# A change to a kernel

A Trainium2 kernel in raw Bass. Each change is traced through the code before it is run; then its result is given, and at the end why.

## The inputs

From the reference program:

~~~python
D_MODEL = 1024
BATCH = 1
SEQ = 1024
DEPTH = 1
DEC_BATCH = 8
DEC_SEQ = 4
PAST_LEN = 1024
PAGE_SIZE = 128
HEAD_DIM = 64
NSA_HEADS = 8
NSA_GROUPS = 2
NSA_HPG = NSA_HEADS // NSA_GROUPS
RET_HEADS = 4
RET_DK = 64
RET_DV = 64
MEM_HEADS = 4
N_MEM = 256
CMP_BLK = 32
CMP_STRIDE = 16
CMP_HID = 256
SLC_BLK = 64
N_SEL = 16
WINDOW = 512
Q_BLK = 128
RET_CHUNK = 128
N_EXPERTS = 32
TOP_K = 4
D_FF = 1024
SWIGLU_LIMIT = 7.0
SWIGLU_ALPHA = 1.702
MOE_BLK = 128
EPS = 1e-6
NEG = -1e30
BIG = 1e9
ROPE_BASE = 10000.0
SLC_RATIO = SLC_BLK // CMP_STRIDE
CMP_OVL = CMP_BLK // CMP_STRIDE - 1
NSA_Q_COLS = NSA_HEADS * HEAD_DIM
NSA_KV_COLS = 2 * NSA_GROUPS * HEAD_DIM
NSA_GATE_COLS = 3 * NSA_HEADS
RET_QK_COLS = RET_HEADS * RET_DK
RET_V_COLS = RET_HEADS * RET_DV
MEM_Q_COLS = MEM_HEADS * HEAD_DIM
SPLIT_SIZES = (NSA_Q_COLS, NSA_KV_COLS, NSA_KV_COLS, NSA_KV_COLS, NSA_GATE_COLS,
               RET_QK_COLS, RET_QK_COLS, RET_V_COLS, RET_V_COLS, MEM_Q_COLS)
~~~

The reference program's inputs, by name, type and shape:

~~~text
x_prompt: float32 [1, 1024, 1024]
x_sample: float32 [8, 4, 1024]
mem_prompt: float32 [1, 256, 1024]
cache_cmp_kv: float32 [1, 80, 128, 2, 2, 64]
cache_slc_kv: float32 [1, 80, 128, 2, 2, 64]
cache_win_kv: float32 [1, 8, 512, 2, 2, 64]
state_ret: float32 [1, 8, 4, 64, 64]
cache_mem_kv: float32 [1, 8, 256, 2, 4, 64]
page_table: int32 [8, 8]
norm1_g: float32 [1, 1024]
w_in: float32 [1, 1024, 2584]
q_norm_g: float32 [1, 64]
k_norm_cmp_g: float32 [1, 64]
k_norm_slc_g: float32 [1, 64]
k_norm_win_g: float32 [1, 64]
cmp_pe_k: float32 [1, 32, 64]
cmp_w1_k: float32 [1, 2048, 256]
cmp_w2_k: float32 [1, 256, 64]
cmp_pe_v: float32 [1, 32, 64]
cmp_w1_v: float32 [1, 2048, 256]
cmp_w2_v: float32 [1, 256, 64]
ret_norm_g: float32 [1, 64]
mem_norm_g: float32 [1, 1024]
w_mem_kv: float32 [1, 1024, 512]
mem_q_norm_g: float32 [1, 64]
mem_k_norm_g: float32 [1, 64]
w_out: float32 [1, 1024, 1024]
norm2_g: float32 [1, 1024]
w_router: float32 [1, 1024, 32]
b_router: float32 [1, 32]
w_up: float32 [1, 32, 1024, 2048]
b_up: float32 [1, 32, 2048]
w_down: float32 [1, 32, 1024, 1024]
b_down: float32 [1, 32, 1024]
~~~

## The kernel

This version passes the check below. Parts that the changes do not touch are left out, as marked.

~~~python
import concourse.bass as bass
from concourse import mybir
from contextlib import ExitStack
ALU = mybir.AluOpType
ACT = mybir.ActivationFunctionType
AX = mybir.AxisListType
F32 = mybir.dt.float32
BF16 = mybir.dt.bfloat16
I32 = mybir.dt.int32
P = 128
D = 1024
KC = D // P
S = 1024
PT = S // P
DB, QS = 8, 4
# ... lines 16 to 19 left out
G, HPG = 2, 4
# ... lines 21 to 28 left out
PAGES, PAGE = 8, 128
# ... lines 30 to 32 left out
NE, TOPK, FF = 32, 4, 1024
# ... lines 34 to 39 left out
NOB = max(min((T * TOPK - n) // OB, n * OB_MAX) for n in range(1, NE + 1))
# ... lines 41 to 79 left out
    for pair in range(2):
# ... lines 81 to 153 left out
def load_prompt(k, eng, r, semaphore):
    prompt = k.o["cmp_p"].rearrange("l b (t m r) k g d -> (l b m) t r (k g) d", m=P, r=2)
    rows_of = k.hid.rearrange("p (t a x) -> p t a x", t=4, a=4)
    for jt in range(4):
        eng.dma_start(rows_of[:, jt].rearrange("p a (r d) -> p r a d", r=2)[:, r], prompt[:, jt, r]).then_inc(semaphore[0], 16)
def phase_project(nc, k):
# ... lines 160 to 166 left out
    with ExitStack() as ctx:
        sb = lambda n, s, d=F32: ctx.enter_context(nc.sbuf_tensor(n, s, d))
        ps = lambda n, s, d=F32: ctx.enter_context(nc.psum_tensor(n, s, d))
# ... lines 170 to 217 left out
        def _(sp):
# ... lines 219 to 291 left out
        def _(pool):
# ... lines 293 to 312 left out
        def _(pe):
# ... lines 314 to 436 left out
        def _(act):
# ... lines 438 to 445 left out
            def evict_z(t):
# ... lines 447 to 451 left out
                for n, (c0, cn) in enumerate(slices(t)):
# ... lines 453 to 462 left out
                    nc.scalar.copy(zz[:R, c0:c0 + cn], zp[s % 2][:R, :cn]).then_inc(s_zev, 1)
# ... lines 464 to 470 left out
            def evict_sample():
# ... lines 472 to 478 left out
                for n in range(4):
                    nc.scalar.copy(zz[:SR, 512 * n:512 * n + 512], zp[0][32 * n:32 * n + 32, :]).then_inc(s_zev, 1)
# ... lines 481 to 503 left out
            def evict_post(t, step):
# ... lines 505 to 507 left out
                if step == 2:
                    act.wait_ge(s_pt, g + 1)
                    if t >= NT:
                        nc.scalar.copy(k.mkT[:, :, (t - NT) * P:(t - NT + 1) * P], pt[g % 2][:, 0:2, :]).then_inc(s_ptev, 1)
# ... lines 512 to 518 left out
                if step == 3 and t < NT:
                    act.wait_ge(s_pt, g + 3)
                    nc.scalar.copy(k.rT[:, 0:4, :R], pt[g % 2][:, :, :R]).then_inc(s_ptev, 1)
                    act.wait_ge(s_pt, g + 4)
                    nc.scalar.copy(k.rT[:, 4:6, :R], pt[(g + 1) % 2][:, 0:2, :R]).then_inc(s_ptev, 1)
# ... lines 524 to 537 left out
        def _(dve):
# ... lines 539 to 601 left out
            def retention(t):
# ... lines 603 to 606 left out
                for pair in range(2):
                    for a in range(2):
                        own = slice(64 * a, 64 * a + 64)
                        state = Rbd[pair][own, own]
                        ins = nc.vector.scalar_tensor_tensor(out=state, in0=state, scalar=C[own, at["decay"]][:, pair:pair + 1],
                                                             in1=oR[own, 256 + 64 * pair:320 + 64 * pair], op0=ALU.mult, op1=ALU.add)
# ... lines 613 to 635 left out
def phase_compress(nc, k):
    i, o, at, C, B = k.i, k.o, k.at, k.C, k.B
    SEQ = [("T", 0, 0), ("T", 0, 1), ("M", 0, 0), ("M", 0, 1), ("T", 1, 0), ("S", 0, 0), ("T", 1, 1), ("N", 0, 0),
           ("S", 0, 1), ("M", 1, 0), ("T", 2, 0), ("S", 1, 0), ("M", 1, 1), ("T", 2, 1), ("N", 1, 0), ("S", 1, 1),
           ("M", 2, 0), ("S", 2, 0), ("M", 2, 1), ("N", 2, 0), ("S", 2, 1)]
    with ExitStack() as ctx:
        sb = lambda n, s, d=F32: ctx.enter_context(nc.sbuf_tensor(n, s, d))
        ps = lambda n, s, d=F32: ctx.enter_context(nc.psum_tensor(n, s, d))
        sem = k.sem
        xT = [sb(f"x2T{j}", [P, 4, G, 512]) for j in range(2)]
# ... lines 646 to 671 left out
        s_t, s_te = sem("pairs_transposed"), [sem("pairs_evicted_dve"), sem("pairs_evicted_act")]
# ... lines 673 to 686 left out
        for op, gi, kv in SEQ:
            if op == "T":
                first_t[gi, kv] = nt_
                nt_ += SRC[gi][1] * G
            if op == "M":
# ... lines 692 to 695 left out
        nT = lambda gi: SRC[gi][1] * G
# ... lines 697 to 699 left out
        def _(sp):
# ... lines 701 to 709 left out
            for j, n in enumerate(("k", "v")):
# ... lines 711 to 718 left out
        def _(pool):
# ... lines 720 to 724 left out
        def _(act):
# ... lines 726 to 728 left out
            for op, gi, kv in SEQ:
                nb = SRC[gi][1]
                if op == "T":
                    for m in range(nT(gi)):
                        n = first_t[gi, kv] + m
                        if n % 2 == 1:
# ... lines 735 to 741 left out
                            nc.scalar.copy(by_phase(xT[kv][:, m // G, m % G, :]), in_order(tp[n % 3])).then_inc(s_te[1], 1)
# ... lines 743 to 749 left out
                if op == "M":
# ... lines 751 to 773 left out
        def _(pe):
            ident = C[:, at["ident"]]
            def retention():
# ... lines 777 to 779 left out
                for e in range(2):
                    pe.wait_ge(s_te[e], done_by(3, e))
# ... lines 782 to 798 left out
            for op, gi, kv in SEQ:
                b0, nb = SRC[gi]
                if op == "T":
# ... lines 802 to 808 left out
                    for m in range(nT(gi)):
                        n = first_t[gi, kv] + m
                        if n >= 3:
                            for e in range(2):
                                pe.wait_ge(s_te[e], done_by(n - 2, e))
                        for jt in range(4):
                            if gi != 1:
                                mm = nc.tensor.transpose(tp[n % 3][:, jt, :], x2_of[gi][m // G][:, jt, kv * G + m % G, :], ident)
                                continue
                            for r in range(2):
                                c0 = 256 * r + 64 * (kv * G + m % G)
                                mm = nc.tensor.matmul(tp[n % 3][64 * r:64 * r + 64, jt, :], k.x2_rows[m // G][:, jt, c0:c0 + 64], ident,
                                                      start=True, stop=True)
                        mm.then_inc(s_t, 1)
                if op == "M":
# ... lines 824 to 834 left out
                    for e in range(2):
                        pe.wait_ge(s_te[e], done_by(n_t, e))
                    for hh in range(2):
# ... lines 838 to 845 left out
                        if gi == 0 and hh == 0:
                            pe.wait_ge(s_bp, kv + 1)
                            for part in range(2):
                                mm = nc.tensor.matmul(bp[:, HID * kv + part:HID * kv + part + 1], sq_r[:, part * P:part * P + P], share[:],
# ... lines 850 to 853 left out
                if op == "S":
# ... lines 855 to 857 left out
                    h4 = lambda hh: hid[:, kv, hh, :nb * 126].rearrange("p (b g n) -> p g b n", g=G, n=NCMP)
                    if kv == 0:
# ... lines 860 to 862 left out
                        for g in range(G):
# ... lines 864 to 867 left out
                    else:
                        if gi >= 1:
                            pe.wait_ge(s_vc, gi)
                        for b in range(nb):
                            for g in range(G):
                                for hh in range(2):
                                    mm = nc.tensor.matmul(vcp[:NCMP, (b * G + g) * HD:(b * G + g + 1) * HD],
# ... lines 875 to 883 left out
        def _(dve):
# ... lines 885 to 906 left out
            def turned(gi, kv):
                for m in range(nT(gi)):
                    n = first_t[gi, kv] + m
                    if n % 2 == 0:
# ... lines 911 to 915 left out
                        nc.vector.tensor_copy(by_phase(xT[kv][:, m // G, m % G, :]), in_order(tp[n % 3])).then_inc(s_te[0], 1)
# ... lines 917 to 949 left out
            for op, gi, kv in SEQ:
# ... lines 951 to 954 left out
                if (op, gi, kv) == ("M", 2, 0):
                    normalise()
                if op == "T":
                    turned(gi, kv)
                if op == "M" and gi == 0:
# ... lines 960 to 981 left out
def phase_prompt(nc, k):
    i, o, at, C, B = k.i, k.o, k.at, k.C, k.B
    wide = lambda x: UNITS[x][1] >= 4 and UNITS[x][0] in ("L", "W")
    win = lambda qt: list(range(max(0, qt - 4), qt + 1))
    UNITS = []
    for qt in range(PT):
        UNITS.append(("C", qt, 0))
        for c in range(HPG):
            for kind in ("L", "W"):
                UNITS.append((kind, qt, c))
# ... lines 992 to 997 stand in the diff
            if not 0 <= y < len(UNITS) or x - y != (1 if UNITS[y][1] >= 4 else 2):
                continue
            kind, qt, c = UNITS[y]
            if kind in ("C", "M"):
                parts = [[0], [1]]
            else:
                tiles = list(enumerate(range(qt + 1) if kind == "L" else win(qt)))
                parts = [tiles[n:n + 2] for n in range(0, len(tiles), 2)]
            pending += [(y, part) for part in parts]
        room = DUE[UNITS[x][0]] if x < len(UNITS) and UNITS[x][1] >= 4 else len(pending)
        AT.append(list(range(len(STEPS), len(STEPS) + min(room, len(pending)))))
# ... lines 1009 to 1016 stand in the diff
        ex_by.append(n)
    banks = lambda x: (0, 1) if wide(x) else (x % 2,)
    with ExitStack() as ctx:
        sb = lambda n, s, d=F32: ctx.enter_context(nc.sbuf_tensor(n, s, d))
        ps = lambda n, s, d=F32: ctx.enter_context(nc.psum_tensor(n, s, d))
        sem = k.sem
        identb, causb, winb = sb("ident_b", [P, P], BF16), sb("causal_b", [P, P], BF16), sb("winlow_b", [P, P], BF16)
        cmpb = sb("cmpmask_b", [P, PT, NCMP], BF16)
        kcz = sb("kc_by_group", [P, 2 * NCMP])
        Pb = [sb(f"P{j}", [P, G, 1664]) for j in range(2)]
        spare = [t[:].rearrange("p t x -> p (t x)") for t in (k.rg, k.oret, k.rT)]
# ... lines 1028 to 1033 stand in the diff
        ptp = [ps(f"PTp{j}", [P, 512]) for j in range(2)]
        op = [ps(f"attn_out{j}", [P, 512]) for j in range(2)]
        s_m, s_sg = sem("masks_ready"), sem("gates_ready")
        s_sc, s_nm, s_ex, s_p = sem("scores_done"), sem("neg_max_ready"), sem("exp_done"), sem("p_scaled")
        s_t, s_te = sem("p_transposed"), sem("pT_evicted")
        s_rt, s_re = sem("ret_transposed"), sem("ret_evicted")
        s_pv, s_o = sem("value_step_done"), sem("attn_out_copied")
        s_dc, s_out, s_z = sem("prompt_dve_chain"), sem("ret_state_stored"), sem("zero_ready")
        s_qz = sem("queries_zeroed")
        pbuf = lambda qt, c: Pb[(HPG * qt + c) % 2]
        base = lambda kind: 0 if kind == "L" else 1024
        width = lambda kind, qt: P * (qt + 1 if kind == "L" else len(win(qt)))
        block = ctx.enter_context(nc.Block())
        @block.sync
        def _(sp):
            for h in range(4):
                own = slice(64 * (h % 2), 64 * (h % 2) + 64)
                sp.dma_start(o["ret_p"][0, 0, h], k.Rbd[h // 2][own, own]).then_inc(s_out, 16)
            sp.dma_start(k.slot_dram.rearrange("e (r s) w -> (e r) (s w)", r=4), i["empty_slots"].rearrange("e (r s) w -> (e r) (s w)", r=4)).then_inc(s_out, 16)
            sp.wait_ge(s_z, 1)
# ... lines 1054 to 1062 stand in the diff
            sp.wait_ge(s_sc, ex_by[-1])
            load_memory(sp, k, (4, 5))
        @block.gpsimd
        def _(pool):
# ... lines 1067 to 1072 stand in the diff
            ident = C[:, at["ident"]]
            def scores(x):
                kind, qt, c = UNITS[x]
                q = slice(qt * P, qt * P + P)
                t = sc[x % 2]
                before = [y for y in range(max(0, x - 2), x) if set(banks(y)) & set(banks(x))]
                for y in before:
                    pe.wait_ge(s_nm if UNITS[y][0] == "C" else s_ex, ex_by[y])
                mask = lambda out, m, stop=True: nc.tensor.matmul(out, identb[:], m, start=False, stop=stop)
                if kind == "C":
                    for cc in range(HPG):
                        nc.tensor.matmul(t[:, cc * 2 * NCMP:(cc + 1) * 2 * NCMP], k.qT[:, cc, q], kcz[:], start=cc == 0, stop=False)
                    mm = mask(t[:, 0:8 * NCMP], cmpb[:, qt, :].unsqueeze(1).broadcast_to([P, 8, NCMP]))
                elif kind == "M":
# ... lines 1087 to 1091 left out
                else:
                    kT, first = (k.ksT, 0) if kind == "L" else (k.kwT, win(qt)[0])
                    n = width(kind, qt)
                    def part(gg, c0, c1, stop=False):
# ... lines 1096 to 1099 left out
                    if not wide(x):
                        for gg in range(G):
                            part(gg, 0, n)
                        for gg in range(G):
                            mm = mask(t[:, 512 * gg + n - P:512 * gg + n], causb[:])
                    else:
                        low = kind == "W"
                        for gg in range(G):
                            part(gg, 0, 512, stop=not low)
                        for gg in range(G):
                            part(gg, 512, n)
                        for gg in range(G):
# ... lines 1112 to 1117 left out
            def turn(y):
                x, part = STEPS[y]
                kind, qt, c = UNITS[x]
                pe.wait_ge(s_p, x + 1)
                if y >= 2:
                    pe.wait_ge(s_te, y - 1)
                out = ptp[y % 2]
                if kind == "C":
                    for cc in range(HPG):
                        mm = nc.tensor.transpose(out[:NCMP, cc * P:cc * P + P], Pc[:, 2 * cc + part[0], :], ident)
                elif kind == "M":
                    for h in range(4):
                        mm = nc.tensor.transpose(out[:, h * P:h * P + P], Pm[:, h, part[0] * P:part[0] * P + P], ident)
                else:
                    p = pbuf(qt, c)
                    for n, (j, kt) in enumerate(part):
                        for g in range(G):
# ... lines 1135 to 1145 stand in the diff
                    if g == 0 and qt == 0:
                        pe.wait_ge(s_re, NT)
                    if g == 0 and qt:
                        pe.wait_ge(s_o, 2 * qt - 1)
                    mm = nc.tensor.matmul(ob[64 * g:64 * g + 64, :], k.vc[:, DB, 64 * g:64 * g + 64], src[:NCMP, :], start=True, stop=False)
                elif kind == "M":
                    if part[0] == 0 and qt:
                        pe.wait_ge(s_o, 2 * qt)
                    for h in range(4):
# ... lines 1155 to 1166 stand in the diff
                if t >= 2:
                    pe.wait_ge(s_re, t - 1)
                for m in range(2):
                    mm = nc.tensor.transpose(op[t % 2][:, m * P:m * P + rows(t)], k.oret[:rows(t), t, m * P:m * P + P],
                                             ident[:rows(t), :rows(t)])
                mm.then_inc(s_rt, 1)
            pe.wait_ge(s_m, 1)
# ... lines 1174 to 1187 stand in the diff
                kind, qt, c = UNITS[x]
                t, r = sc[x % 2], x % 4
                act.wait_ge(s_nm, ex_by[x] - wide(x))
                if kind == "C":
# ... lines 1192 to 1195 left out
                if kind == "M":
                    if qt:
                        act.wait_ge(s_t, last_step[("M", qt - 1, 0)] + 1)
# ... lines 1199 to 1204 left out
                job = HPG * qt + c - 2
                if job >= 0:
                    act.wait_ge(s_t, last_step[(kind, job // HPG, job % HPG)] + 1)
                w, b = width(kind, qt), base(kind)
                for g in range(G):
# ... lines 1210 to 1215 left out
                        ins.then_inc(s_ex, 1)
            def evict(y):
                x, part = STEPS[y]
                kind = UNITS[x][0]
# ... lines 1220 to 1228 stand in the diff
                nc.scalar.copy(k.mixT[:, 4:6, t * P:t * P + rows(t)], src).then_inc(s_re, 1)
            nc.scalar.activation(k.gate[:, 0:PT, :], k.gate[:, 0:PT, :], ACT.Sigmoid).then_inc(s_sg, 1)
            nc.scalar.activation(k.gate[:SR, PT, :], k.gate[:SR, PT, :], ACT.Sigmoid).then_inc(s_sg, 1)
            for x in range(len(AT)):
                for y in AT[x][:1]:
                    evict(y)
                if x < len(UNITS):
                    exponentials(x)
                for y in AT[x][1:]:
                    evict(y)
        @block.vector
        def _(dve):
# ... lines 1241 to 1245 left out
            def maxima(x):
                kind, qt, c = UNITS[x]
# ... lines 1248 to 1252 left out
                if kind == "C":
                    s3 = t[:, 0:8 * NCMP].rearrange("p (h n) -> p h n", h=8)
                    link(red(cst[:, 0, :], s3))
                    if qt:
                        dve.wait_ge(s_t, last_step[("C", qt - 1, 0)] + 1)
                    ins = nc.vector.tensor_tensor(Pc[:], s3, bc(cst[:, 0, :], NCMP), ALU.add)
                elif kind == "M":
                    ins = red(nm[:, r, :].rearrange("p (i a) -> p a i", a=2), t[:].rearrange("p (a i n) -> p a i n", a=2, i=2))
                elif not wide(x):
                    ins = red(nm[:, r, 0:2], t[:].rearrange("p (g n) -> p g n", g=G)[:, :, 0:width(kind, qt)])
# ... lines 1263 to 1267 left out
            def scale(x):
                kind, qt, c = UNITS[x]
                r = x % 4
                dve.wait_ge(s_ex, ex_by[x])
                if kind == "C":
                    link(nc.vector.tensor_reduce(cst[:, 1, :], Pc[:], AX.X, ALU.add))
                    link(nc.vector.reciprocal(cst[:, 1, :], cst[:, 1, :]))
                    branch = k.gate[:, qt, :].rearrange("p (g c x) -> p c g x", g=G, x=3)[:, :, :, 0]
                    link(nc.vector.tensor_tensor(cst[:, 2, :].rearrange("p (c g) -> p c g", g=G),
                                                 cst[:, 1, :].rearrange("p (c g) -> p c g", g=G), branch, ALU.mult))
# ... lines 1278 to 1280 left out
                elif kind == "M":
                    link(nc.vector.reciprocal(rs[:, r, :], den[:, r, :]))
                    ins = nc.vector.tensor_tensor(Pm[:], Pm[:], bc(rs[:, r, :], 256), ALU.mult)
                else:
                    link(nc.vector.reciprocal(rs[:, r, 0:G], den[:, r, 0:G]))
                    w, b = width(kind, qt), base(kind)
                    for g in range(G):
                        p = pbuf(qt, c)[:, g, b:b + w]
                        gt = (g * HPG + c) * 3 + (1 if kind == "L" else 2)
                        ins = nc.vector.tensor_scalar(p, p, rs[:, r, g:g + 1], k.gate[:, qt, gt:gt + 1], ALU.mult, ALU.mult)
                ins.then_inc(s_p, 1)
            def output(n):
# ... lines 1293 to 1299 stand in the diff
                    nc.vector.tensor_copy(k.mixT[:, 0:4, q], op[qt % 2][:].rearrange("p (c x) -> p c x", c=HPG)).then_inc(s_o, 1)
            def spread_queries():
                dve.wait_ge(s_qz, 1)
                for st in range(2):
                    for g in range(G):
# ... lines 1305 to 1308 left out
                for a in range(2):
                    h = slice(64 * a, 64 * a + 64)
                    for m in range(2):
                        for y in range(2):
# ... lines 1313 to 1319 stand in the diff
            link(nc.vector.memset(kcz[:], 0.0))
            for g in range(G):
                nc.vector.tensor_copy(kcz[64 * g:64 * g + 64, g * NCMP:(g + 1) * NCMP], k.kcT[64 * g:64 * g + 64, DB, :])
            nc.vector.tensor_copy(cmpb[:], B[:, at["cmpmask"]].rearrange("p (t n) -> p t n", t=PT)).then_inc(s_m, 1)
            dve.wait_ge(s_sg, 2)
            copied = 0
            for x in range(len(AT)):
                first = x < len(UNITS) and not wide(x) and not (x and wide(x - 1))
                if first:
                    maxima(x)
                if 1 <= x <= len(UNITS):
# ... lines 1331 to 1338 stand in the diff
            while copied < len(ends):
                output(copied)
                copied += 1
def load_caches(eng, k, pool):
    for b in range(DB // 2):
        for pg in range(PAGES):
            if (pg in POOL_PAGES) != pool:
                continue
            n = b * PAGES + pg
            page = eng.value_load(k.pages[0:1, n:n + 1], min_val=0, max_val=k.i["cache_slc_kv"].shape[1] - 1)
            src = k.i["cache_slc_kv"][0, bass.ds(page, 1)].rearrange("o t k g d -> (o t) (k g d)")
            eng.dma_start(k.nat[:, b, pg, :], src).then_inc(k.s_cache_pool if pool else k.s_cache, 16)
        if not pool:
            w = k.i["cache_win_kv"][0, b].rearrange("(m p) k g d -> p m (k g d)", p=P)
            eng.dma_start(k.natw[:, b], w).then_inc(k.s_cache, 16)
# ... lines 1354 to 1357 left out
def load_w_out(eng, k, half, mix_loaded):
    wv = k.i["w_out"][0]
    c0 = slice(half * 512, half * 512 + 512)
    for g in range(G):
# ... lines 1362 to 1364 left out
def phase_sample(nc, k):
# ... lines 1366 to 1371 left out
    with ExitStack() as ctx:
        sb = lambda n, s, d=F32: ctx.enter_context(nc.sbuf_tensor(n, s, d))
        ps = lambda n, s, d=F32: ctx.enter_context(nc.psum_tensor(n, s, d))
        sem = k.sem
        nat, natw = k.nat, k.natw
# ... lines 1377 to 1382 left out
        PTs = k.qT[:, :, 0:512]
# ... lines 1384 to 1389 left out
        ob = ps("sob", [P, 512])
        s_mem, s_w_mix = k.s_mem, sem("w_out_mix_rows_loaded")
        s_t, s_te = sem("cache_transposed"), [sem("cacheT_evicted_dve"), sem("cacheT_evicted_act")]
# ... lines 1393 to 1395 left out
        s_pv, s_og, s_ot, s_mix = sem("s_values_done"), sem("s_values_copied"), sem("s_out_transposed"), sem("s_mix_written")
# ... lines 1397 to 1399 left out
        s_keys_w, s_vals_w = (sem(f"window_{name}_loaded") for name in ("keys", "values"))
        def load_half(eng, c0, pages, loaded):
            for b in range(NB):
                for pg in pages:
# ... lines 1404 to 1406 left out
                    eng.dma_start(nat[:, b, pg, c0:c0 + P], src[:, c0:c0 + P]).then_inc(loaded(b), 16)
        def load_window_half(eng, c0, semaphore):
            for b in range(NB):
                w = i["cache_win_kv"][0, NB + b].rearrange("(m p) k g d -> p m (k g d)", p=P)
                eng.dma_start(natw[:, b, :, c0:c0 + P], w[:, :, c0:c0 + P]).then_inc(semaphore, 16)
        sp_pages = [pg for pg in range(PAGES) if pg not in POOL_PAGES]
        @block.sync
        def _(sp):
# ... lines 1415 to 1420 left out
            sp.wait_ge(s_pv, 1)
            for m in range(2):
                load_half(sp, P, SP_HALF[m], lambda b: k.s_vals)
            sp.wait_ge(s_pv, 2)
# ... lines 1425 to 1428 left out
        def _(pool):
# ... lines 1430 to 1432 left out
            pool.wait_ge(s_pv, 1)
# ... lines 1434 to 1436 left out
        def _(pe):
            ident = C[:, at["ident"]]
            four = range(4)
            def turn(ch):
# ... lines 1441 to 1446 left out
                for u in four:
# ... lines 1448 to 1453 left out
                    if n >= 3:
                        for e in range(2):
                            pe.wait_ge(s_te[e], evicted(n - 2, e))
                    for m in four:
                        if st == 2:
                            src = nat_m[2 * u + j][:, m % 2, (m // 2) * P:(m // 2 + 1) * P]
                        else:
                            src = nat[:, u, 4 * j + m, 0:P] if j < 2 else natw[:, u, m, 0:P]
                        mm = nc.tensor.transpose(tp[n % 3][:, m, :], src, ident)
                    mm.then_inc(s_t, 1)
            def score(ch):
                st, j = CHUNKS[ch]
                for e in range(2):
                    pe.wait_ge(s_te[e], evicted(4 * ch + 4, e))
                if st == 2:
                    for m in range(2):
                        for u in four:
                            mm = nc.tensor.matmul(ob[32 * u:32 * u + 32, 0:256], Qm(2 * u + j, m), kT[:, ch % 2, u, m * 256:m * 256 + 256],
# ... lines 1472 to 1509 left out
            def values(st):
                if st == 0:
                    pe.wait_ge(s_ex, 4)
                else:
                    pe.wait_ge(s_og, 2)
                steps = [(PTs[:, 2, m * P:(m + 1) * P], lambda b, m=m: natw[:, b, m, P:2 * P]) for m in four]
                steps += [(PTs[:SR, 3, P:2 * P], lambda b: k.vw[:SR, PT, :]), (PTs[:NCMP, 3, 2 * P:3 * P], lambda b: k.vc[:, NB * st + b, :])]
                steps += [(PTs[:, pg // 4, (pg % 4) * P:(pg % 4 + 1) * P], lambda b, pg=pg: nat[:, b, pg, P:2 * P]) for pg in range(PAGES)]
                steps += [(PTs[:SR, 3, 0:P], lambda b: k.vs[:SR, PT, :])]
                for n, (pT, v) in enumerate(steps):
                    if n == 0:
                        pe.wait_ge(s_pe[0], 4 * st + 2)
                        if st == 1:
                            pe.wait_ge(s_vals_w, 16 * NB)
                    if n == 6:
                        pe.wait_ge(s_pe[1], st + 1)
                        if st == 1:
                            pe.wait_ge(k.s_vals, 64 * NB)
                            pe.wait_ge(k.s_vals_pool, 64 * NB)
                    if n in (10, 14):
                        pe.wait_ge(s_pe[0], 4 * st + (3 if n == 10 else 4))
                    for b in four:
                        mm = nc.tensor.matmul(ob[32 * b:32 * b + 32, 0:P], pT[:, 32 * b:32 * b + 32], v(b),
                                              start=n == 0, stop=n == len(steps) - 1)
                mm.then_inc(s_pv, 1)
# ... lines 1535 to 1559 left out
            for e in range(2):
                pe.wait_ge(s_te[e], evicted(20, e))
            turn_p(0)
            values(0)
# ... lines 1564 to 1571 left out
            for y in range(2):
                for m in range(2):
                    for x in four:
                        mm = nc.tensor.matmul(ob[32 * x:32 * x + 32, 256 * y:256 * y + 256], PTs[:, 0, m * P + 32 * x:m * P + 32 * x + 32],
                                              nat_m[2 * x + y][:, m, 256:512], start=m == 0, stop=m == 1)
            mm.then_inc(s_pv, 1)
# ... lines 1578 to 1590 left out
            for e in range(2):
                pe.wait_ge(s_te[e], evicted(32, e))
            turn_p(1)
            values(1)
            first_half(range(6, KC))
            turn_out(1)
        def evict_keys(eng, copy, ch, e):
            for u in range(4):
                n = 4 * ch + u
                if turned_by[n] != e:
                    continue
# ... lines 1602 to 1604 left out
                copy(kT[:, ch % 2, u, :], tp[n % 3][:].rearrange("p a b -> p (a b)")).then_inc(s_te[e], 1)
        @block.scalar
        def _(act):
# ... lines 1608 to 1614 left out
            def turned_p(st):
                act.wait_ge(s_pt, 6 * st + 3)
                nc.scalar.copy(PTs[:, 0, :], tp[1][:].rearrange("p a b -> p (a b)")).then_inc(s_pe[1], 1)
            load_memory(act, k, (6, 7))
            exponential(Pr[:, CM:], sN[:, 64:64 + NCMP], nm[:, 0, 0:1], den[:, 0, 0:1], 1)
            for ch in range(5):
                evict_keys(act, nc.scalar.copy, ch, 1)
            window_softmax(0, 3)
            selected_softmax(0, 2)
            exponential(Pm[:], ob[:, 0:256], nm[:, 2, 0:1], den[:, 2, 0:1], 4)
            turned_p(0)
            act.wait_ge(s_pt, 5)
            act.wait_ge(s_pv, 1)
            load_window_half(act, P, s_vals_w)
            exponential(Pr[:, CM:], sN[:, 64:64 + NCMP], nm[:, 1, 0:1], den[:, 1, 0:1], 5)
            act.wait_ge(s_pv, 2)
            load_w_out(act, k, 0, s_w_mix)
            for ch in range(5, 8):
                evict_keys(act, nc.scalar.copy, ch, 1)
# ... lines 1634 to 1637 left out
        def _(dve):
# ... lines 1639 to 1697 left out
            def turned_window(st):
                dve.wait_ge(s_pt, 6 * st + 1)
                nc.vector.tensor_copy(PTs[:, 2, :], tp[2][:].rearrange("p a b -> p (a b)")).then_inc(s_pe[0], 1)
                dve.wait_ge(s_pt, 6 * st + 2)
                nc.vector.tensor_copy(PTs[:SR, 3, P:2 * P], tp[0][:SR, 0, :])
                nc.vector.tensor_copy(PTs[:NCMP, 3, 2 * P:3 * P], tp[0][:NCMP, 1, :]).then_inc(s_pe[0], 1)
            def turned_selected(st):
                dve.wait_ge(s_pt, 6 * st + 4)
                nc.vector.tensor_copy(PTs[:, 1, :], tp[2][:].rearrange("p a b -> p (a b)")).then_inc(s_pe[0], 1)
                dve.wait_ge(s_pt, 6 * st + 5)
                nc.vector.tensor_copy(PTs[:SR, 3, 0:P], tp[0][:SR, 0, :]).then_inc(s_pe[0], 1)
            def mix(st):
                dve.wait_ge(s_ot, 1 if st == 0 else 3)
                for g in range(G):
# ... lines 1712 to 1728 left out
            mx(nm[:, 2, 0:1], ob[:, 0:256]).then_inc(s_nm, 1)
# ... lines 1730 to 1734 left out
            dve.wait_ge(s_pv, 1)
            nc.vector.tensor_copy(og, ob[:, 0:P]).then_inc(s_og, 1)
            dve.wait_ge(s_pt, 6)
            nc.vector.tensor_copy(PTs[:, 0, 0:2 * P], tp[1][:, 0:2, :].rearrange("p a b -> p (a b)")).then_inc(s_pm, 1)
            cmp_softmax(1)
            mix(0)
            dve.wait_ge(s_pv, 2)
            nc.vector.tensor_copy(om, ob[:]).then_inc(s_og, 1)
# ... lines 1743 to 1759 left out
            dve.wait_ge(s_pv, 3)
            nc.vector.tensor_copy(og, ob[:, 0:P]).then_inc(s_og, 1)
            mix(1)
def phase_moe(nc, k):
    i, at, C, B = k.i, k.at, k.C, k.B
    with ExitStack() as ctx:
        sb = lambda n, s, d=F32: ctx.enter_context(nc.sbuf_tensor(n, s, d))
        ps = lambda n, s, d=F32: ctx.enter_context(nc.psum_tensor(n, s, d))
        sem = k.sem
        w = k.w_out
        nat = k.nat[:].rearrange("p b s x -> p (b s x)")
        natw = k.natw[:].rearrange("p b m x -> p (b m x)")
# ... lines 1772 to 1779 left out
        x2 = [natw[:, 2 * D + D * j:2 * D + D * j + D] for j in range(2)]
# ... lines 1781 to 1785 left out
        hot, M = sb("onehot", [P, 2, TOPK, NE]), sb("chosen", [P, NT, NE])
        v8, i8, f8 = sb("top8", [P, 8]), sb("top8_at", [P, 8], mybir.dt.uint32), sb("top4_at", [P, TOPK])
        gd, gs = sb("gate_exp", [P, 2, TOPK]), sb("gate_sum", [P, 2])
        pair = sb("token_gate", [P, PT, TOPK, 2])
        slot, hd = sb("slot", [P, NE]), sb("slot_hot", [P, TOPK, NE])
# ... lines 1791 to 1797 left out
        got, turned = sb("slot_rows", [P, 2, 32, 2]), sb("slot_columns", [P, 2, 2, 32])
# ... lines 1799 to 1813 left out
        ob = h[0][:, 0:NOB * NE].rearrange("p (n e) -> p n e", n=NOB)
# ... lines 1815 to 1824 left out
        s_t, s_te, s_ted, s_r, s_l = (sem("x2_transposed"), sem("e_hT_ready"), sem("e_hT_ready_dve"), sem("e_routed"),
# ... lines 1826 to 1909 left out
        def _(sp):
# ... lines 1911 to 2000 left out
        def _(pool):
# ... lines 2002 to 2012 left out
            for t in range(PT):
                pool.wait_ge(s_d, t + 1)
                for j in range(TOPK):
                    nc.gpsimd.indirect_dma_start(out=slots, out_offset=at_rows(dest[:, t, j:j + 1]),
                                                 in_=pair[:, t, j, :], in_offset=None).then_inc(s_sc, 16)
# ... lines 2018 to 2058 left out
        def _(pe):
# ... lines 2060 to 2081 left out
            def turn(t):
                for y in range(2):
                    pe.wait_ge(s_x2, 2 * t + 1 + y)
                    if t >= 1:
                        pe.wait_ge(s_te, 2 * t - 1 + y)
# ... lines 2087 to 2090 left out
            def turn_sample(y):
                pe.wait_ge(s_x2, 2 * PT + 1 + y)
                pe.wait_ge(s_te, 2 * PT - 1 + y)
                nc.tensor.transpose(tp[y][:, 0, :], x2[0][:, y * P:y * P + P], ident).then_inc(s_t, 1)
            def router(t):
                if t >= 1:
                    pe.wait_ge(s_l, t)
                for y in range(2):
                    pe.wait_ge(s_te, 2 * t + 1 + y)
# ... lines 2100 to 2103 left out
            def router_parts(t):
                for y in range(2):
                    pe.wait_ge(s_te, 2 * t + 1 + y)
# ... lines 2107 to 2115 left out
            def router_sample(y):
                if y == 0:
                    pe.wait_ge(s_te, 2 * PT + 1)
# ... lines 2119 to 2126 left out
            def ranks(t):
# ... lines 2128 to 2132 left out
                nc.tensor.matmul(rk[:R, 0:NE], B[:, at["before"]][:, :R], M[:, t, :], start=False, stop=True).then_inc(s_rk, 1)
# ... lines 2134 to 2238 left out
        def _(act):
# ... lines 2240 to 2249 left out
            def evict(t):
                for y in range(2):
# ... lines 2252 to 2254 left out
                    nc.scalar.copy(hT_e[:, 4 * y:4 * y + 4, :], tp[y][:]).then_inc(s_te, 1)
                if t < PT - 1:
                    act.wait_ge(s_ra, t + 1)
                    nc.scalar.copy(partial, rp[:, P:2 * P]).then_inc(s_rb, 1)
# ... lines 2259 to 2282 left out
            nc.scalar.copy(hT_e[:, 0, :], tp[0][:, 0, :]).then_inc(s_te, 1)
# ... lines 2284 to 2299 left out
            nc.scalar.copy(gate, spread[:, 8 * NE:16 * NE]).then_inc(s_gc, 1)
# ... lines 2301 to 2305 left out
            def body(n, N, e, behind=None):
                need(act, s_yT, n * 8)
                if isinstance(n, int):
                    nc.scalar.copy(gate_n[:, n % 2], gate[:, bass.ds(e * 8, 8)]).then_inc(s_gn, 1)
# ... lines 2310 to 2312 left out
                nc.scalar.copy(bd[:], k.bdT[:, bass.ds(e * 8, 8)]).then_inc(s_bd, 1)
# ... lines 2314 to 2342 left out
        def _(dve):
# ... lines 2344 to 2374 left out
            def choose(t):
                R = rows(t)
                L = k.logits[:R, t % 2, :]
# ... lines 2378 to 2387 left out
                V.tensor_tensor(before_me[:, t + 1, :], before_me[:, t, :], M[:, t, :], ALU.add).then_inc(s_m, 1)
# ... lines 2389 to 2392 left out
            def destinations(t):
# ... lines 2394 to 2397 left out
                if t < PT:
# ... lines 2399 to 2401 left out
                    V.tensor_scalar(pair[:, t, :, 1], gd[:, t % 2, :], gs[:, t % 2:t % 2 + 1], None, ALU.mult).then_inc(s_d, 1)
# ... lines 2403 to 2423 left out
            V.tensor_copy(number[:], C[:NE, at["part"]].broadcast_to([NE, P]))
# ... lines 2425 to 2475 left out
            link(V.scalar_tensor_tensor(out=mine[:, 0:1], in0=op[1][0][:NE, NE:NE + 1], scalar=float(NE), in1=C[:NE, at["part"]],
                                        op0=ALU.mult, op1=ALU.subtract))
# ... lines 2478 to 2615 left out
def program(nc, i, o, at):
    k = Ctx()
    k.i, k.o = i, o
    with ExitStack() as ctx:
        taken = []
        def sem(name):
            taken.append(nc.alloc_semaphore(name))
# ... lines 2623 to 2636 left out
        k.cnt, k.key, k.order = sb("expert_rows", [P, NE]), sb("size_key", [P, NE]), sb("expert_order", [P, NE], I32)
        k.buT, k.bdT = sb("b_up_T", [P, NE * 16]), sb("b_down_T", [P, NE * 8])
        k.early = sb("w_up0", [P, 2, KC, 512])
        with ExitStack() as att:
# ... lines 2641 to 2643 left out
            part = lambda off, a, b: shared[:, off:off + a * b].rearrange("p (a b) -> p a b", a=a)
# ... lines 2645 to 2656 left out
            k.pe_c, k.gkc, k.s_enc = k.key[:].rearrange("p (j c) -> p j c", j=2), k.cnt[:, 0:1], sem("encodings_loaded")
# ... lines 2658 to 2681 left out
            with ExitStack() as dec:
                k.nat = dec.enter_context(nc.sbuf_tensor("cache_rows", [P, DB // 2, PAGES, 256], F32))
                k.natw = dec.enter_context(nc.sbuf_tensor("window_rows", [P, DB // 2, 4, 256], F32))
# ... lines 2685 to 2731 left out
~~~

## The check

Each version is built for the chip and then run in the instruction-level simulator with its race detector on. The run must end, and the outputs must be finite and agree with the reference within bounds. A version can fail by a data race, a semaphore race, a deadlock, NaN or inf, wrong values, a read of memory that it has not written, or a refusal by the build. The simulator fills memory that was never written with NaN and refuses most reads of bytes that still belong to an earlier tile.

## Change 1, to the kernel above

~~~diff
--- before.py
+++ after.py
@@ -992,6 +992,7 @@
             if c == 0:
                 UNITS.append(("M", qt, 0))
     DUE = {"L": 3, "W": 3, "M": 2, "C": 2}
+    PAIRS, MAX_CREDIT = 12, 4
     STEPS, AT, last_step, pending = [], [], {}, []
     for x in range(len(UNITS) + 4):
         for y in (x - 2, x - 1):
@@ -1009,8 +1010,54 @@
         for _ in AT[x]:
             last_step[UNITS[pending[0][0]]] = len(STEPS)
             STEPS.append(pending.pop(0))
-    last_q = [last_step[("W", qt, HPG - 1)] for qt in range(PT)]
     NPT, LAG = 4, 2
+    paired = lambda u: UNITS[u][0] in ("L", "W") and UNITS[u][1] < PT - 1
+    JOBS, even = [], {}
+    for y, (u, part) in enumerate(STEPS):
+        kind, qt, c = UNITS[u]
+        if not paired(u):
+            JOBS.append((y,))
+        elif c % 2 == 0:
+            even[kind, qt, c, part[0][0]] = y
+        else:
+            JOBS.append((even[kind, qt, c - 1, part[0][0]], y))
+    last_pair = max(n for n, job in enumerate(JOBS) if len(job) == 2)
+    job_of = {y: n for n, job in enumerate(JOBS) for y in job}
+    last_m = [max(n for n, job in enumerate(JOBS) if UNITS[STEPS[job[0]][0]][:2] == ("M", qt)) for qt in range(PT)]
+    last_q = [max(n for n, job in enumerate(JOBS) if UNITS[STEPS[job[0]][0]][:2] == ("W", qt)) for qt in range(PT)]
+    JOBS_AT, issued_by, n_jobs, credit = [], [], 0, 0
+    for x in range(len(AT)):
+        JOBS_AT.append([])
+        for n in range(0, len(AT[x]), 2):
+            turned = AT[x][n:n + 2]
+            credit, run = min(credit + len(turned), MAX_CREDIT), []
+            while n_jobs < len(JOBS) and JOBS[n_jobs][-1] <= turned[-1] - LAG and credit >= len(JOBS[n_jobs]):
+                kind, qt, _ = UNITS[STEPS[JOBS[n_jobs][0]][0]]
+                if kind == "M" and qt and (last_q[qt - 1] >= n_jobs - len(run) or last_q[qt - 1] >= (issued_by[x - 2] if x > 1 else 0)):
+                    break
+                credit -= len(JOBS[n_jobs])
+                run.append(n_jobs)
+                n_jobs += 1
+            JOBS_AT[x].append(run)
+        issued_by.append(n_jobs)
+    SINGLE = [y for y, (u, part) in enumerate(STEPS) if not paired(u)]
+    slot, earlier_job = {}, {}
+    for r, y in enumerate(SINGLE):
+        slot[y] = r % NPT
+        if r >= NPT:
+            earlier_job[y] = job_of[SINGLE[r - NPT]]
+    owner, held = [-1] * PAIRS, {}
+    for y, (u, part) in enumerate(STEPS):
+        kind, qt, c = UNITS[u]
+        if not paired(u):
+            continue
+        n = job_of[y]
+        if n not in held:
+            held[n] = min(range(PAIRS), key=lambda q: owner[q])
+            if owner[held[n]] >= 0:
+                earlier_job[y] = owner[held[n]]
+            owner[held[n]] = n
+        slot[y] = 2 * held[n] + c % 2
     ex_by, n = [], 0
     for x in range(len(UNITS)):
         n += 2 if wide(x) else 1
@@ -1028,6 +1075,9 @@
         zero, Pm = spare[0][:, 0:D], spare[0][:, D:2 * D].rearrange("p (h n) -> p h n", h=4)
         PTs = [spare[1][:, 512 * j:512 * j + 512] for j in range(NPT)]
         Pc = spare[2][:, 0:8 * NCMP].rearrange("p (h n) -> p h n", h=8)
+        rows_of = [t.rearrange("p b m x -> p (b m x)") for t in (k.nat[:], k.natw[:])]
+        pair_home = lambda q: rows_of[q // 8][:, 1024 * (q % 8):1024 * (q % 8) + 1024].rearrange("p (c x) -> p c x", c=2)
+        turned_home = lambda y: pair_home(slot[y] // 2)[:, slot[y] % 2, :] if paired(STEPS[y][0]) else PTs[slot[y]]
         nm, den, rs = sb("neg_max", [P, 4, 4]), sb("den", [P, 4, 4]), sb("p_scale", [P, 4, 4])
         cst = sb("cmp_stats", [P, 3, 8])
         sc = [ps(f"scores{j}", [P, 1024]) for j in range(2)]
@@ -1054,9 +1104,10 @@
             for rows_dram in (k.acc_dram, k.h_dram):
                 sp.dma_start(rows_dram[T:T + PAD, :].rearrange("(b p) d -> p b d", p=PAD // 2),
                              zero[:PAD // 2].unsqueeze(1).broadcast_to([PAD // 2, 2, D])).then_inc(s_out, 16)
-            load_caches(sp, k, False)
             sp.dma_start(o["win_s"].rearrange("l b s k g d -> (l b) s (k g d)")[:, :WIN - QS, :],
                          i["cache_win_kv"].rearrange("l b s k g d -> (l b) s (k g d)")[:, QS:, :]).then_inc(s_out, 16)
+            sp.wait_ge(s_pv, last_pair + 1)
+            load_caches(sp, k, False)
             sp.wait_ge(s_out, 16 * 7 + 16)
             sp.wait_ge(s_t, last_step[("M", PT - 1, 0)] + 1)
             load_memory(sp, k, (0, 1))
@@ -1067,6 +1118,7 @@
             nc.gpsimd.memset(zero[:], 0.0).then_inc(s_z, 1)
             nc.gpsimd.memset(k.Qf, 0.0)
             nc.gpsimd.memset(k.Qm_all, 0.0).then_inc(s_qz, 1)
+            pool.wait_ge(s_pv, last_pair + 1)
             load_caches(pool, k, True)
         @block.tensor
         def _(pe):
@@ -1135,11 +1187,12 @@
                             c0 = base(kind) + j * P
                             mm = nc.tensor.transpose(out[:, (2 * n + g) * P:(2 * n + g + 1) * P], p[:, g, c0:c0 + P], ident)
                 mm.then_inc(s_t, 1)
-            def values(y):
+            def values(n):
+                y = JOBS[n][-1]
                 x, part = STEPS[y]
                 kind, qt, c = UNITS[x]
                 pe.wait_ge(s_te, y + 1)
-                src = PTs[y % NPT]
+                src = turned_home(y)
                 ob = op[(qt + (kind == "M")) % 2]
                 if kind == "C":
                     g = part[0]
@@ -1155,12 +1208,20 @@
                         b = 64 * (h % 2)
                         mm = nc.tensor.matmul(ob[b:b + 64, (h // 2) * P:(h // 2 + 1) * P], k.mv[:, part[0], h * 64:h * 64 + 64],
                                               src[:, h * P:h * P + P], start=part[0] == 0 and h < 2, stop=part[0] == 1 and h >= 2)
+                elif not paired(x):
+                    v = k.vs if kind == "L" else k.vw
+                    for m, (j, kt) in enumerate(part):
+                        for g in range(G):
+                            mm = nc.tensor.matmul(ob[64 * g:64 * g + 64, c * P:c * P + P], v[:, kt, 64 * g:64 * g + 64],
+                                                  src[:, (2 * m + g) * P:(2 * m + g + 1) * P], start=False,
+                                                  stop=kind == "W" and kt == qt and c == HPG - 1)
                 else:
                     v = k.vs if kind == "L" else k.vw
-                    for n, (j, kt) in enumerate(part):
+                    pair = pair_home(slot[y] // 2)
+                    for m, (j, kt) in enumerate(part):
                         for g in range(G):
-                            mm = nc.tensor.matmul(ob[64 * g:64 * g + 64, c * P:c * P + P], v[:, kt, 64 * g:64 * g + 64],
-                                                  src[:, (2 * n + g) * P:(2 * n + g + 1) * P], start=False,
+                            mm = nc.tensor.matmul(ob[64 * g:64 * g + 64, (c - 1) * P:(c + 1) * P], v[:, kt, 64 * g:64 * g + 64],
+                                                  pair[:, :, (2 * m + g) * P:(2 * m + g + 1) * P], start=False,
                                                   stop=kind == "W" and kt == qt and c == HPG - 1)
                 mm.then_inc(s_pv, 1)
             for t in range(NT):
@@ -1174,14 +1235,13 @@
             for x in range(len(AT)):
                 if x < len(UNITS):
                     scores(x)
-                for n in range(0, len(AT[x]), 2):
-                    for y in AT[x][n:n + 2]:
+                for m, run in enumerate(JOBS_AT[x]):
+                    for y in AT[x][2 * m:2 * m + 2]:
                         turn(y)
-                    for y in AT[x][n:n + 2]:
-                        if y >= LAG:
-                            values(y - LAG)
-            for y in range(len(STEPS) - LAG, len(STEPS)):
-                values(y)
+                    for n in run:
+                        values(n)
+            for n in range(n_jobs, len(JOBS)):
+                values(n)
         @block.scalar
         def _(act):
             def exponentials(x):
@@ -1220,9 +1280,9 @@
                 w = NCMP if kind == "C" else P
                 n = 512 if kind in ("C", "M") else 2 * P * len(part)
                 act.wait_ge(s_t, y + 1)
-                if y >= NPT:
-                    act.wait_ge(s_pv, y - NPT + 1)
-                nc.scalar.copy(PTs[y % NPT][:w, 0:n], ptp[y % 2][:w, 0:n]).then_inc(s_te, 1)
+                if y in earlier_job:
+                    act.wait_ge(s_pv, earlier_job[y] + 1)
+                nc.scalar.copy(turned_home(y)[:w, 0:n], ptp[y % 2][:w, 0:n]).then_inc(s_te, 1)
             for t in range(NT):
                 act.wait_ge(s_rt, t + 1)
                 src = op[t % 2][:, 0:2 * P].rearrange("p (m x) -> p m x", m=2)[:, :, :rows(t)]
@@ -1293,7 +1353,7 @@
                 qt = n // 2
                 q = slice(qt * P, qt * P + P)
                 if n % 2 == 0:
-                    dve.wait_ge(s_pv, last_step[("M", qt, 0)] + 1)
+                    dve.wait_ge(s_pv, last_m[qt] + 1)
                     nc.vector.tensor_copy(k.mixT[:, 6:8, q], op[(qt + 1) % 2][:, 0:256].rearrange("p (i x) -> p i x", i=2)).then_inc(s_o, 1)
                 else:
                     dve.wait_ge(s_pv, last_q[qt] + 1)
@@ -1313,7 +1373,7 @@
                             dst = k.Qm_all[h].rearrange("p (x y m r) -> p x y m r", x=4, y=2, m=2)[:, :, y, m, 16 * y + (2 * m + a) * QS:16 * y + (2 * m + a + 1) * QS]
                             src = k.mqT[h, m, S:T].rearrange("p (x y q) -> p x y q", y=2, q=QS)[:, :, y]
                             nc.vector.tensor_copy(dst, src)
-            ends = [e for qt in range(PT) for e in (last_step[("M", qt, 0)], last_q[qt])]
+            ends = [e for qt in range(PT) for e in (last_m[qt], last_q[qt])]
             nc.vector.tensor_copy(identb[:], C[:, at["ident"]])
             nc.vector.tensor_copy(causb[:], B[:, at["causal"]])
             nc.vector.tensor_copy(winb[:], B[:, at["winlow"]])
@@ -1331,8 +1391,7 @@
                     scale(x - 1)
                 if x < len(UNITS) and not first:
                     maxima(x)
-                issued = AT[x - 1][-1] if x >= 1 and AT[x - 1] else -1
-                while copied < len(ends) and ends[copied] + LAG <= issued:
+                while x >= 1 and copied < len(ends) and ends[copied] < issued_by[x - 1]:
                     output(copied)
                     copied += 1
             spread_queries()
~~~

### Trace

**Step 1. Hunks in order.**
- Constants: `PAIRS, MAX_CREDIT = 12, 4`.
- Job planner: builds `JOBS`, `JOBS_AT`, `issued_by`, `slot`, `earlier_job`, `last_pair`, `last_m`, `last_q`. Two-step jobs serve L/W with qt < 7; all else is single.
- Buffers: pairs live in `k.nat` and `k.natw`; singles keep the four `PTs` homes.
- sync and gpsimd: `load_caches` moves behind `s_pv >= last_pair + 1`.
- tensor: `values(n)` takes a job; a pair becomes one 256-column matmul into `op`.
- tensor loop: `JOBS_AT` runs replace the fixed lag.
- scalar: `evict` waits on `earlier_job` and writes `turned_home(y)`.
- vector: `output` waits on job numbers, triggered by `issued_by`.

**Step 2. Does the pair storage fit?** `nat` holds 4·8·256 = 8192 fp32 per partition, 8 pairs of 1024; `natw` holds 4·4·256 = 4096, 4 pairs. `rows_of[q // 8]` with q = 0..11 covers exactly 12. Every L/W `evict` writes 256 columns per tile of its part, and the pair matmul reads `(2 * m + g) * P`, at most 512 columns, for the same part in both halves. L and W have equal tile lists for c and c−1 at one qt, so nothing unwritten is read.

**Step 3. Is the pair matmul legal?** The output is `(c - 1) * P:(c + 1) * P`, 256 fp32 in one bank on 64 partitions; the moving operand is [128, 2, 128], stepping partitions only in dim 0. C's matmul carries `start=True` over all 512 columns of each 64-partition half and is first in job order. Later ones use `start=False`, so they add. The operands are legal.

**Step 4. Can the cache loads overwrite pairs?** The DMAs wait for `s_pv >= last_pair + 1`. TensorE matmuls complete in program order, so every pair read is finished. Every pair eviction precedes its job through `pe.wait_ge(s_te, y + 1)`. The moved wait orders them. Whether an earlier phase still reads `nat` lies in lines left out.

**Step 5. Can M wait on an output not yet issued?** M waits `s_o >= 2 * qt`. The planner breaks unless `last_q[qt - 1] < issued_by[x - 2]`, so DVE copies that output by iteration x−1 from jobs already issued. The break closes this.

**Step 6. Which single slots does qt = 7 use?** For qt 0..6 the singles are Ca, Cb, Ma, Mb: 4 per tile, 28 in all. Then qt = 7: Ca r=28 slot 0, Cb slot 1, L0a slot 2, L0b slot 3, L0c r=32 slot 0. So `earlier_job[L0c]` is the job of C7a. `evict(L0c)` thus runs `act.wait_ge(s_pv, earlier_job[y] + 1)` and needs C7a's values.

The next transposes: L0d, then W0a. `turn(W0a)` runs `pe.wait_ge(s_te, y - 1)`, which needs evictions through y−2 = L0c. Question: is job C7a issued on TensorE before `turn(W0a)`?

**Step 7. Order of turned steps.** At qt = 6, L has 7 tiles (4 parts) and W has 5 (3 parts). `DUE` turns 3 steps per L or W unit and 2 per C or M:
- x=65: Ma Mb | L1a
- x=66: L1b L1c | L1d
- x=67: W1a W1b | W1c
- x=68: L2a L2b | L2c
- x=69: L2d W2a | W2b
- x=70: W2c L3a
- x=71: L3b L3c | L3d
- x=72: W3a W3b | W3c
- x=73: C7a C7b
- x=74: L0a L0b | L0c
- x=75: L0d W0a | W0b

**Step 8. Credit by hand, from the best start.** Job Ma needs `JOBS[n_jobs][-1] <= turned[-1] - LAG`, so it goes at L1a at the earliest. Credit there is at most 4, and 3 after it. Whatever came before, no start is better.
- L1b L1c: 4 (capped); Mb, pair L1a; 1 left.
- L1d: 2; pair L1b; 0.
- W1a W1b: 2; pair L1c; 0. W1c: 1.
- L2a L2b: 3; pair L1d; 1. L2c: 2; pair W1a; 0.
- L2d W2a: 2; pair W1b; 0. W2b: 1.
- W2c L3a: 3; pair W1c; 1.
- L3b L3c: 3; pair L3a; 1. L3d: 2; pair L3b; 0.
- W3a W3b: 2; pair L3c; 0. W3c: 1.
- C7a C7b: 3; pair L3d; 1.
- L0a L0b: 3; pair W3a; 1. L0c: 2; pair W3b; 0.
- L0d W0a: 2; pair W3c; 0.
- W0b: 1; C7a; 0.

**Step 9. Does the count depend on the grouping?** Mb, 14 pairs and C7a cost 1 + 28 + 1 = 30. Credit after Ma is 3. Steps L1b through L0d give 3+3+4+3+4+3+2+4 = 26, so 29 at most by L0d, even with no cap loss. C7a therefore cannot be issued before W0a is turned, under any grouping.

**Step 10. The cycle.** At x = 75 TensorE issues `turn(L0d)`, which needs only the L0b eviction; L0b's earlier job M6b ran at x = 66. Then `turn(W0a)` waits for the L0c eviction. ScalarE's `evict(L0c)` waits for `s_pv` of C7a. TensorE issues C7a only after `turn(W0b)`, later on the same in-order instruction stream. Nobody else increments `s_pv` here. Neither engine moves.

**Step 11. Remaining places, briefly.** Earlier tiles reuse a single slot only one whole tile later, so qt < 7 singles do not meet this. Pairs at qt = 6: c=2 takes 7 homes while about 3 jobs of c=1 are left, within 12. `output` on DVE follows `issued_by[x - 1]`, and the trailing jobs are reached by the final loops, but the stall comes first.

**Step 12. Weighing.** The finding is fixed by counts in the program, not by timing, so every schedule meets it. No race or wrong value was found on printed lines ahead of it. The forecast is a deadlock in the prompt phase at qt = 7: TensorE held at `turn(W0a)`, ScalarE at `evict(L0c)`.

Verdict before the run: it deadlocks (chance of passing: 4 in 100).

### Result

The version deadlocked.

~~~text
DeadlockException: Deadlock detected!
simulate(): machine quiescent with 25 timeline(s) still parked — deadlock:
  core 0 I-4099: parked on SemWait { wait: SyncWait { sync_type: semaphore, id: 127, ant_name: Some("value_step_done"), wait_mode: sem_ge_imm, wait_value: Some(90), wait_reg: None }, receive_overhead_ns: 0 }
  core 0 I-4396: parked on SemWait { wait: SyncWait { sync_type: semaphore, id: 127, ant_name: Some("value_step_done"), wait_mode: sem_ge_imm, wait_value: Some(90), wait_reg: None }, receive_overhead_ns: 8 }
  core 0 I-6354: parked on SemWait { wait: SyncWait { sync_type: semaphore, id: 124, ant_name: Some("pT_evicted"), wait_mode: sem_ge_imm, wait_value: Some(157), wait_reg: None }, receive_overhead_ns: 29 }
  core 0 I-7487: parked on SemWait { wait: SyncWait { sync_type: semaphore, id: 127, ant_name: Some("value_step_done"), wait_mode: sem_ge_imm, wait_value: Some(91), wait_reg: None }, receive_overhead_ns: 8 }
[cut]
~~~

## Trying a fix

Steps 6 to 10 found this. I-7487, "value_step_done" 91, is `evict(L0c)` waiting for C7a, job 90. I-6354, "pT_evicted" 157, is `turn(W0a)`, step 158. The two waits for 90 are `last_pair + 1` before `load_caches`. The message is cut. From qt = 7 on, the planner must drain jobs by `LAG` alone.

~~~diff
--- before.py
+++ after.py
@@ -1032,5 +1032,5 @@
             turned = AT[x][n:n + 2]
             credit, run = min(credit + len(turned), MAX_CREDIT), []
-            while n_jobs < len(JOBS) and JOBS[n_jobs][-1] <= turned[-1] - LAG and credit >= len(JOBS[n_jobs]):
+            while n_jobs < len(JOBS) and JOBS[n_jobs][-1] <= turned[-1] - LAG and (credit >= len(JOBS[n_jobs]) or turned[-1] > JOBS[last_pair][-1]):
                 kind, qt, _ = UNITS[STEPS[JOBS[n_jobs][0]][0]]
                 if kind == "M" and qt and (last_q[qt - 1] >= n_jobs - len(run) or last_q[qt - 1] >= (issued_by[x - 2] if x > 1 else 0)):
~~~

The group C7a C7b now issues every remaining pair, and L0a L0b issues C7a and C7b, before `turn(W0a)`. Later four-slot reuses are covered by the lag of two. A job's eviction wait asks no more than the group's last `turn`. M7 still finds `last_q[6]` in `issued_by[x - 2]`. Earlier tiles keep their credit plan. The remaining risk is a hidden race of the moved cache loads or a later phase, which the stalled run did not reach. Chance of passing: 88 in 100.

The patched version passed the check.

The run confirms that the cycle is gone and that no fault hid behind it in the simulator; the patched version was not run on a chip. The patch cures the fault and gives up credit pacing from C7a on. "must drain jobs by `LAG` alone" is too strong: forcing the jobs up to and including the one whose slot is needed next would do, since jobs are issued in order. The planner still compares no job with `earlier_job`, so for earlier tiles a check there is worth adding.

## Why change 1 failed

The rule is that a job which frees a slot must be issued before TensorE's in-order queue waits on that slot's next fill. It comes from the code: credit ignores when a slot is needed again. The original kernel issued `values(y - LAG)` with `LAG` 2 below `NPT` 4, so reuse never outran issue.

A chip would hang too: the Trainium skill's PSUM page has ScalarE's queue strict FIFO and TensorE's matmuls in program order.

The trace in hindsight. The forecast was right, by the right cause. Steps 6 to 10 decided it and they hold; step 9's count settles it without relying on the exact grouping. Step 8's schedule stops with job 88 issued, which fits the values in the message. Step 4 rested partly on left-out lines for earlier users of `nat`; the patched version keeps the pair storage in `nat` and `natw` and the moved cache loads, and it passed, which answers this for the simulator.

To carry over. When a fixed lag between filling and draining buffers is replaced by a credit schedule, count whether the job that frees each slot is issued before the same in-order queue waits on the slot's next fill. Check especially where the mix of paired and single work changes, as at the last query tile here.
